# A change to a kernel

A Trainium2 kernel in raw Bass for eight cores. Each change is traced through the code before it is run; then its result is given, and at the end why.

## The inputs

From the reference program:

~~~python
D_MODEL = 1024
BATCH = 1
SEQ = 1024
DEPTH = 1
CHUNK = 64
N_MEM = 256
RMS_EPS = 1e-6
NEG_INF = -1e30
D_FF = 2816
ML_HEADS = 4
ML_DV = D_MODEL // 8
ML_DQK = ML_DV // 2
ML_V_W = ML_HEADS * ML_DV
ML_QK_W = ML_HEADS * ML_DQK
CONV_W = 4
SW_QHEADS = 8
SW_KVHEADS = 2
SW_DH = 64
SW_Q_W = SW_QHEADS * SW_DH
SW_KV_W = SW_KVHEADS * SW_DH
WINDOW = 128
WIN_CHUNKS = WINDOW // CHUNK
ROPE_THETA = 500000.0
ROT_DIM = SW_DH // 4
MX_HEADS = 4
MX_DH = 128
MX_W = MX_HEADS * MX_DH
N_BRANCH = 3
IN_SIZES = (ML_QK_W, ML_QK_W, ML_V_W, ML_HEADS, ML_HEADS, ML_V_W,
            SW_Q_W, SW_KV_W, SW_KV_W, MX_W, N_BRANCH * D_MODEL)
IN_TOTAL = int(sum(IN_SIZES))
IN_SPLITS = [int(s) for s in np.cumsum(IN_SIZES)[:-1]]
kernel_name = "hybrid_mlstm_swa_memattn_macaron"
~~~

The reference program's inputs, by name, type and shape, before any split over the cores:

~~~text
x: float32 [1, 1024, 1024]
mem: float32 [1, 256, 1024]
positions: int32 [1, 1024]
ffn1_norm: float32 [1, 1024]
ffn1_w_in: float32 [1, 1024, 5632]
ffn1_w_out: float32 [1, 2816, 1024]
mix_norm: float32 [1, 1024]
mem_norm: float32 [1, 1024]
w_in: float32 [1, 1024, 5896]
b_gate: float32 [1, 3072]
ml_conv_q: float32 [1, 4, 256]
ml_conv_k: float32 [1, 4, 256]
ml_b_i: float32 [1, 4]
ml_b_f: float32 [1, 4]
ml_out_norm: float32 [1, 512]
sw_q_norm: float32 [1, 64]
sw_k_norm: float32 [1, 64]
sw_sinks: float32 [1, 8]
mx_w_kv: float32 [1, 1024, 1024]
mx_q_norm: float32 [1, 128]
mx_k_norm: float32 [1, 128]
w_br_ml: float32 [1, 512, 1024]
w_br_sw: float32 [1, 512, 1024]
w_br_mx: float32 [1, 512, 1024]
w_out: float32 [1, 1024, 1024]
ffn2_norm: float32 [1, 1024]
ffn2_w_in: float32 [1, 1024, 5632]
ffn2_w_out: float32 [1, 2816, 1024]
~~~

## The kernel

This version passes the check below. Parts that the changes do not touch are left out, as marked.

~~~python
import math
from contextlib import ExitStack
import numpy as np
import concourse.bass as bass
from concourse import mybir
F32 = mybir.dt.float32
F32R = mybir.dt.float32r
I32 = mybir.dt.int32
ALU = mybir.AluOpType
ACT = mybir.ActivationFunctionType
AX = mybir.AxisListType
CORES = 8
P = 128
D = 1024
KD = D // P
T = 1024
HT = T // 2
# ... lines 18 to 26 left out
WIN = 192
# ... lines 28 to 32 left out
NGATE = 6
# ... lines 34 to 43 left out
B_V = B_MEM + 8
B_CQ = B_V + 4
# ... lines 46 to 49 left out
B_MO = B_MQ + 2
B_GATE = B_MO + 4
B_BR = B_GATE + 4 * NGATE
B_OUT = B_BR + 12
B_FFN2 = B_OUT + 8
NB = B_FFN2 + 6 * FG
RAWS, RAWS_OWN, RAWS2 = 4, 8, 17
UNITS_HELD = 4
SPLITS, SPLITS2 = 4, 3
# ... lines 59 to 73 left out
PI_IN = 3.1415925
def win_block(g):
    return B_FFN2 + 4 * g + 2 * max(g - 2, 0)
# ... lines 77 to 92 stand in the diff
def split_index(n):
    i = SPLIT_AT[n]
    if n < B_FFN2:
# ... lines 96 to 102 stand in the diff
FACTOR = {P1: A11, P2: A12, P4: A22}
FIRST_ORDER = (P1, P2, P5, P6, P3, P7, P4)
ORDER = (P1, P5, P6, P7, P2, P3, P4)
# ... lines 106 to 127 left out
UNIT = {_u: _j for _j, _u in enumerate(UNITS)}
# ... lines 129 to 137 left out
OUT_BANK = {P1: 4, P5: 0, P2: 4, P4: 0, P7: 4, P6: 0, P3: 4}
# ... lines 139 to 197 left out
def build(nc, xT, xrows, memT, pos, ceil_d, neg_d, wts, cols_d, const_d, sel_d, bg_d, out):
    with ExitStack() as top:
        def sem(name):
            return top.enter_context(nc.semaphore(name))
        def era(side):
            st = ExitStack()
            def sb(name, shape, dt=F32):
                return st.enter_context(nc.sbuf_tensor(name, shape, dt, side=side))
            return st, sb
# ... lines 207 to 210 left out
        base, sb = era("left")
# ... lines 212 to 214 left out
        over, sb_over = era("left")
# ... lines 216 to 229 left out
        e0, sb = era("left")
        over, sb_over = era("left")
        hs_free = sb_over("hs_free", [P, 7, 4, HT])
        over.close()
        hs_hi = sb("hs_hi", [P, 7, 4, HT], F32R)
        over, sb_over = era("left")
        hs_sums = sb_over("hs_sums", [P, 7, 4, HT])
        over.close()
        hs_lo = sb("hs_lo", [P, 7, 4, HT], F32R)
        e0.close()
        e3, sb = era("left")
        third, fourth = ([sb(f"{n}_{part}", [P, 1024], F32R)[:, :] for part in ("hi", "lo")] for n in ("third", "fourth"))
        whi, wlo = ([x[:, 2 * i:2 * i + 2, :].rearrange("p a b -> p (a b)") for i in range(2)] + [third[o], fourth[o]]
                    for o, x in enumerate((unit_his, unit_los)))
# ... lines 244 to 250 left out
        em_, sb = era("left")
        mh_hi = sb("mh_hi", [P, KD, NMEM], F32R)
        mh_lo = sb("mh_lo", [P, KD, NMEM], F32R)
# ... lines 254 to 261 stand in the diff
        es_, sb = era("left")
        sq = sb("sq", [P, 4, HT])
        acc = sb("acc", [P, 2, HT])
        mem_sqs = sb("mem_sqs", [P, KD * NMEM])
        mem_rs = sb("mem_rs", [P, NMEM])
        es_.close()
        eh.close()
        eo, sb = era("left")
        o_hi = sb("o_hi", [P, KD, P], F32R)
        o_lo = sb("o_lo", [P, KD, P], F32R)
        sel_r = sb("sel_r", [NGATE, NGATE * P], F32R)[:, :]
        bg_hi, bg_lo = (sb(n, [NGATE, HT], F32R)[:, :] for n in ("bg_hi", "bg_lo"))
        raw += [sb(f"raw{RAWS + i}", [P, 1024]) for i in range(RAWS_OWN)]
        right, sb = era("right")
        to_line(sb, "right_edge", LINE - TOP % LINE)
        e1, sb = era("right")
        x1 = sb("x1", [P, KD, T])
        e2m, sb = era("right")
        memx = sb("memx", [P, KD, NMEM])
        e2m.close()
        e2f, sb = era("right")
        sa = sb("sa", [P, 2, HT])
        uf = sb("uf", [P, 2, 2, HT])
        e2u, sb = era("right")
        over, sb_over = era("right")
        us_free = sb_over("us_free", [P, 7, HT])
        over.close()
        us_hi = sb("us_hi", [P, 7, HT], F32R)
        over, sb_over = era("right")
# ... lines 291 to 296 left out
        e2u.close()
        e2f.close()
        e1.close()
        ex, sb = era("right")
        x_tok = sb("x_tok", [P, D])
        m0, sb = era("right")
# ... lines 303 to 312 left out
        r1, sb = era("right")
# ... lines 314 to 318 left out
        r1.close()
        r2, sb = era("right")
        sel = sb("sel", [NGATE, 8 * P])
        bg = sb("bg", [NGATE, HT])
        negrow = sb("negrow", [1, 2 * P])
# ... lines 324 to 330 stand in the diff
        v_win = sb("v_win", [P, 2, P])
        p_mx = sb("p_mx", [P, MXH, NMEM])
        pt_mx = sb("pt_mx", [P, 2 * MXH, P])
        p_sw = sb("p_sw", [P, SWH, P])
# ... lines 335 to 341 stand in the diff
        m_sw, nb_sw, sum_sw, ri_sw, es_in, es = (sb(n, [P, SWH]) for n in ("m_sw", "nb_sw", "sum_sw", "ri_sw", "es_in", "es"))
        r2.close()
# ... lines 344 to 351 stand in the diff
        f_sa = sb("f_sa", [P, 2, FW])
        f_u = sb("f_u", [P, 2, FW])
        whi += [sb(f"whi{SPLITS + i}", [P, 1024], F32R)[:, :] for i in range(SPLITS2)]
        wlo += [sb(f"wlo{SPLITS + i}", [P, 1024], F32R)[:, :] for i in range(SPLITS2)]
# ... lines 356 to 359 left out
        e2, sb = era("right")
        raw += [sb(f"raw{RAWS + i}", [P, 1024]) for i in range(RAWS_OWN, RAWS2)]
        e2.close()
        ex.close()
        right.close()
        ez.close()
        eo.close()
        el.close()
        e3.close()
        base.close()
        def flat(ap):
            return ap.rearrange("p a b -> p (a b)")
# ... lines 372 to 376 left out
        ktok_flat = flat(ktok[:, :, :])
# ... lines 378 to 381 left out
        h_own_parts = [(slice(0, 5), p_mxf[:, 0:5 * WIN].rearrange("p (k n) -> p k n", k=5)),
# ... lines 383 to 402 left out
        bank = [pair[i // 2][:, (i % 2) * HT:(i % 2 + 1) * HT] for i in range(8)]
        raw_loaded = [sem(f"raw_loaded{i}") for i in range(RAWS + RAWS2)]
        hi_by = {e: sem(f"hi_by_{e}") for e in ("pool", "act")}
        lo_by = {e: sem(f"lo_by_{e}") for e in ("pool", "dve")}
        block_done = sem("block_done")
        unit_sum, unit_hi, unit_ready, unit_done, copied, summed = (
            sem(n) for n in ("unit_sum", "unit_hi", "unit_ready", "unit_done", "products_copied", "products_summed"))
        ssq_ready, rms1_ready, rs1_ready, rows_ready = (sem(n) for n in ("ssq_ready", "rms1_ready", "rs1_ready", "rows_ready"))
        hs_filled, hs_kept, hs_used, hs_last, hs_rounded, hs_ready = (
            sem(n) for n in ("hs_filled", "hs_kept", "hs_used", "hs_last", "hs_rounded", "hs_ready"))
        const_in, cols_in, own_in = (
            sem(n) for n in ("const_in", "cols_in", "own_in"))
        x_in = [sem(f"x_in{i}") for i in range(NT)]
        out_done = sem("out_done")
        mem_sq, mem_sum, mem_rms, mem_h, mem_hi, mem_ready = (
            sem(n) for n in ("mem_sq", "mem_sum", "mem_rms", "mem_h", "mem_hi", "mem_ready"))
        h_hi_ready, h_ready, sq_ready, sq_used, sum_ready, rms_ready, rs_ready = (
            sem(n) for n in ("h_hi_ready", "h_ready", "sq_ready", "sq_used", "sum_ready", "rms_ready", "rs_ready"))
        a_silu, uf_ready, u_hi_ready, u_ready, o_full, x_added = (
            sem(n) for n in ("a_silu", "uf_ready", "u_hi_ready", "u_ready", "o_full", "x_added"))
        xt_turned, xt_copied, k_copied = (
            sem(n) for n in ("xt_turned", "xt_copied", "k_copied"))
        z_ready, z_soft, w_arg, rws_arg, rows_exp, cw_turned, cwt_ready = (
            sem(n) for n in ("z_ready", "z_soft", "w_arg", "rws_arg", "rows_exp", "cw_turned", "cwt_ready"))
        own_scaled, own_hi = sem("own_scaled"), sem("own_hi")
        conv_done, k_silu, r1_done = (sem(n) for n in ("conv_done", "k_silu", "r1_done"))
        c_squared, c_sum, c_rms, ck_ready, cv_ready = (
            sem(n) for n in ("c_squared", "c_sum", "c_rms", "ck_ready", "cv_ready"))
        v_full, v_used, kt_turned, kt_copied, state_done, cst_ready = (
            sem(n) for n in ("v_full", "v_used", "kt_turned", "kt_copied", "state_done", "cst_ready"))
        cq_squared, sk_squared, sq_scaled, sq_squared, sv_copied = (
            sem(n) for n in ("cq_squared", "sk_squared", "sq_scaled", "sq_squared", "sv_copied"))
        k_sum, k_rms, k_norm, k_swap, k_ready, stats_done, rq_rms = (
            sem(n) for n in ("k_sum", "k_rms", "k_norm", "k_swap", "k_ready", "stats_done", "rq_rms"))
        sin_arg, rope_ready, q_swap, q_ready = (sem(n) for n in ("sin_arg", "rope_ready", "q_swap", "q_ready"))
# ... lines 438 to 458 stand in the diff
            sem(n) for n in ("f_silu", "f_prod", "f_turned", "f_ut_hi", "f_ut", "f_out", "y_ready"))
        dve_own, act_own = sem("dve_own"), sem("act_own")
        block = top.enter_context(nc.Block())
        def half(t):
            return slice(t * HT, (t + 1) * HT)
        def loaded(n):
            return raw_loaded[raw_slot(n)], 16 * LOADS[n]
        def raw_of(n):
            return raw[raw_slot(n)]
        def split_signal(n):
            return lo_by[lo_engine(n)], LO_COUNT[n]
        def split_slot(n):
            s = split_index(n)[0]
            return whi[s], wlo[s]
        def split_hi(eng, n):
            before = split_index(n)[1]
            if before is not None:
                eng.wait_ge(block_done, before + 1)
            else:
                eng.wait_ge(unit_done, IN_DONE + 2 * max(SPLIT_AT[n] - 1, 0))
            eng.wait_ge(*loaded(n))
            w, r = split_slot(n)[0][:, :], raw_of(n)[:, :]
            if hi_engine(n) == "act":
                eng.activation(w, r, ACT.Copy).then_inc(hi_by["act"], 1)
            else:
                eng.tensor_scalar(w, r, 1.0, 0.0, ALU.mult, ALU.add).then_inc(hi_by["pool"], 1)
        def split_lo(eng, n):
# ... lines 486 to 488 left out
            if n != B_K:
                eng.tensor_tensor(lo[:, :], raw_of(n)[:, :], hi[:, :], ALU.subtract).then_inc(done, 1)
            else:
                wide_hi, wide_raw = (w.rearrange("p (k n) -> p k n", k=KD) for w in (hi[:, :], raw_of(n)[:, :]))
                eng.tensor_tensor(wide_hi[:, :, 64:100], wide_raw[:, :, 0:36], wide_hi[:, :, 0:36], ALU.subtract).then_inc(done, 1)
        def act_splits(act, first, end):
            for n in range(first, end):
                if is_split(n) and hi_engine(n) == "act":
                    split_hi(act, n)
        def dve_splits(dve, first, end):
            for n in range(first, end):
                if is_split(n) and lo_engine(n) == "dve":
                    split_lo(dve, n)
# ... lines 502 to 558 left out
        def round_unit(eng, j):
# ... lines 560 to 567 left out
            eng.activation(unit_slot(j)[0], unit_whole(j), ACT.Copy).then_inc(unit_hi, 1)
        def rest_unit(eng, j):
            eng.wait_ge(unit_hi, j + 1)
            eng.tensor_tensor(unit_slot(j)[1], unit_whole(j), unit_slot(j)[0], ALU.subtract).then_inc(unit_ready, 1)
# ... lines 572 to 601 left out
        def split_x(eng, o):
            k, t = BY_HALF[o]
            eng.wait_ge(h_hi_ready, o + 1)
            eng.scalar_tensor_tensor(h_lo[:, k, half(t)], x1[:, k, half(t)], col("mix", k), h_hi[:, k, half(t)],
                                     ALU.mult, ALU.subtract).then_inc(h_ready, 1)
        @block.sync
        def _(sp):
            def load_first(m):
                if m >= RAWS:
                    sp.wait_ge(*first_split(m - RAWS))
                sp.dma_start(raw[m % RAWS][:, :], wts[m]).then_inc(raw_loaded[m % RAWS], 16)
            def load(n):
                if n >= B_FFN2 + RAWS + RAWS2:
# ... lines 615 to 624 stand in the diff
                    sp.wait_ge(h_own_ready, 1)
                elif n >= RAWS:
                    m = n - RAWS
                    sp.wait_ge(*(split_signal(m) if is_split(m) else (block_done, m + 1)))
                else:
                    sp.wait_ge(*first_split(FIRST + n - RAWS))
                sp.dma_start(raw_of(n)[:, :], wts[FIRST + n]).then_inc(raw_loaded[raw_slot(n)], 16)
            def load_rows(j):
                sp.dma_start(x_rows[:, j, :], xrows[j]).then_inc(x_in[j], 16)
            sp.dma_start(cols[:, :], cols_d).then_inc(cols_in, 16)
# ... lines 635 to 642 left out
            sp.wait_ge(hs_filled, len(FILLS))
            for k in range(KD):
                sp.dma_start(x1[:, k, :], xT[:, k, :]).then_inc(x_in[k], 16)
            for m in range(RAWS, FIRST):
                load_first(m)
            sp.wait_ge(unit_done, UNIT["in", NF - 1, P5] + 1)
            sp.dma_start(cst[:, :], const_d).then_inc(const_in, 16)
            for n in range(RAWS):
                load(n)
            sp.wait_ge(u_ready, len(U_READY))
            sp.dma_start(memx[:, :, :], memT).then_inc(cols_in, 16)
            for n in LOAD_ORDER[RAWS:]:
                load(n)
            for i in range(2):
                sp.wait_ge(y_ready, i + 1)
                sp.dma_start(out[:, half(i)], y_out[:, half(i)]).then_inc(out_done, 16)
            sp.wait_ge(out_done, 32)
        @block.gpsimd
        def _(pool):
# ... lines 662 to 667 left out
            def last_operand(k):
                pool.wait_ge(hs_ready, k + 1)
                first, second = hs_sums[:, P4, k, :], hs_sums[:, P6, k, :]
                pool.tensor_tensor(first, first, second, ALU.subtract).then_inc(hs_last, 1)
# ... lines 672 to 707 left out
        def _(pe):
            def passes(dst, w_hi, w_lo, m_hi, m_lo, first, last):
                pe.matmul(dst, w_hi, m_hi, start=first, stop=False)
                pe.matmul(dst, w_hi, m_lo, start=False, stop=False)
                return pe.matmul(dst, w_lo, m_hi, start=False, stop=last)
# ... lines 713 to 715 left out
            def row_weight(n, c):
                hi, lo = split_slot(n)
                return hi[:, half(c)], lo[:, half(c)]
# ... lines 719 to 742 left out
            def part_of_product(tile, i, k):
                hi, lo = unit_slot(UNIT["in", tile, i])
                w = slice(k * P, (k + 1) * P)
                dst = bank[product_bank(tile, i)]
# ... lines 747 to 796 left out
            def product_out(p, i):
# ... lines 798 to 801 left out
                for d in range(4):
# ... lines 803 to 811 left out
                    dst = bank[OUT_BANK[i] + d]
# ... lines 813 to 922 left out
            for b in range(4):
# ... lines 924 to 939 left out
                for late in {0: (), 1: (0, 1)}.get(b, (b,)):
                    for c in range(2):
                        mm = values(late, c, NT - 1)
                    mm.then_inc(block_done, 1)
            def own_group(into, first, n, first_token, tokens):
                pe.wait_ge(*loaded(n))
                pe.wait_ge(v_used, V_BANK.index(into) + 1)
                dst = bank[into][:, first:first + tokens]
# ... lines 948 to 950 left out
                mm.then_inc(block_done, 1)
# ... lines 952 to 957 left out
            pe.wait_ge(h_own_ready, 1)
# ... lines 959 to 969 left out
            pe.wait_ge(*loaded(n))
# ... lines 971 to 974 left out
            mm.then_inc(block_done, 1)
# ... lines 976 to 986 left out
            pe.matmul(bank[1][:, 256:256 + WIN], blk64, k_sq, start=True, stop=True).then_inc(k_sum, 1)
# ... lines 988 to 997 left out
            pe.matmul(bank[6][:, 256:256 + WIN], perm, k_win[:, :], start=True, stop=True).then_inc(k_swap, 1)
            def gate_group(g):
                dst = bank[g % 2]
# ... lines 1001 to 1005 left out
                    pe.wait_ge(own_scaled, 3)
                for part in (bg_hi, bg_lo):
# ... lines 1008 to 1020 stand in the diff
            pe.wait_ge(*mo_done)
            pe.wait_ge(ck_ready, 1)
# ... lines 1023 to 1027 left out
            pe.matmul(bank[3], perm, flat(q_sw[:, :, :]), start=True, stop=True).then_inc(q_swap, 1)
            gate_group(1)
            def turn_mx(first, end):
                pe.wait_ge(*mx_prob)
# ... lines 1032 to 1053 left out
            pe.wait_ge(*sw_prob)
# ... lines 1055 to 1057 left out
            pe.wait_ge(*mx_pt)
# ... lines 1059 to 1068 left out
            pe.wait_ge(*mq_ready)
# ... lines 1070 to 1074 left out
            pe.wait_ge(*sw_pt)
# ... lines 1076 to 1088 left out
            pe.wait_ge(*sc_ready)
            pe.wait_ge(*qd_ready)
            pe.wait_ge(*y_c_done)
# ... lines 1092 to 1094 left out
            pe.wait_ge(*y_b_done)
# ... lines 1096 to 1098 left out
                               start=False, stop=h == 3, skip_group_check=True)
            mm.then_inc(ml_by_pe, 1)
            gate_group(5)
# ... lines 1102 to 1108 stand in the diff
                for t in range(2):
# ... lines 1110 to 1119 stand in the diff
                if t == 0:
                    pe.wait_ge(*t_arg)
                for k in range(4):
                    mm = pe.transpose(bank[6 + t][:, k * P:(k + 1) * P], mg[:, t, k * P:(k + 1) * P], ident)
                mm.then_inc(mt_turned, 1)
            def turn_x2(t):
                pe.wait_ge(x2_ready, t + 1)
                for k in range(4):
                    mm = pe.transpose(bank[6 + t][:, k * P:(k + 1) * P], x_tok[:, (4 * t + k) * P:(4 * t + k + 1) * P], ident)
                mm.then_inc(h2_turned, 1)
# ... lines 1130 to 1141 stand in the diff
            def project(q):
                for c in range(2):
                    n = wout_block(q) + c
                    pe.wait_ge(*split_signal(n))
                    if c == 0:
                        pe.wait_ge(f_ut, q + 1)
                    for t in range(2):
                        mm = passes(bank[6 + t], ut_hi[:, q % 2, c, :], ut_lo[:, q % 2, c, :], *row_weight(n, t),
# ... lines 1150 to 1152 left out
                    mm.then_inc(block_done, 1)
# ... lines 1154 to 1160 left out
            for g in range(FG):
                if g >= 4:
                    pe.wait_ge(f_prod, g - 3)
                for b in range(4):
                    n = win_block(g) + b
                    pe.wait_ge(*split_signal(n))
# ... lines 1167 to 1171 left out
                    mm.then_inc(block_done, 1)
# ... lines 1173 to 1184 left out
        def _(act):
# ... lines 1186 to 1197 left out
            def keep_fill(f):
# ... lines 1199 to 1201 left out
                if col == 0:
                    act.activation(hs_hi[:, (P1, P2)[k // 4], k % 4, :], b, ACT.Copy, scale=gain).then_inc(hs_kept, 1)
                elif k < 4:
                    act.activation(hs_sums[:, P7, k, :], b, ACT.Copy, scale=gain).then_inc(hs_kept, 1)
# ... lines 1206 to 1373 left out
            act.wait_ge(block_done, B_V + 4)
            act.wait_ge(h_own_ready, 1)
            for k, own in h_own_parts:
                act.activation(o_hi[:, k, :], own[:, :, WIN - P:WIN], ACT.Copy).then_inc(own_hi, 1)
            act.wait_ge(own_in, 64)
            act.activation(sel_r, sel[:, 0:NGATE * P], ACT.Copy).then_inc(own_hi, 1)
            act.activation(bg_hi, bg[:, :], ACT.Copy).then_inc(own_hi, 1)
            act.wait_ge(block_done, B_CQ + 4)
# ... lines 1382 to 1384 left out
            act.activation(ktok_flat[:, 0:8 * P], wide[3], ACT.Copy).then_inc(kt_copied, 1)
            act.wait_ge(block_done, B_SK + 1)
            act.activation(k_win[:, :], bank[1][:, 0:WIN], ACT.Copy)
            act.activation(k_sq, bank[1][:, 0:WIN], ACT.Square).then_inc(sk_squared, 1)
            act.wait_ge(kt_turned, 2)
            act.activation(ktok_flat[:, 8 * P:2 * NPRE * P], wide[3][:, 0:(2 * NPRE - 8) * P], ACT.Copy).then_inc(kt_copied, 1)
            act.wait_ge(sq_scaled, 1)
            act.activation(sq_sq, bank[2], ACT.Square).then_inc(sq_squared, 1)
            act.wait_ge(block_done, B_SV + 1)
            act.activation(flat(v_win[:, :, :]), bank[3][:, 0:2 * P], ACT.Copy).then_inc(sv_copied, 1)
# ... lines 1395 to 1398 left out
            act.activation(k_rstd, bank[1][:, 256:256 + WIN], ACT.Sqrt, bias=col("eps"), scale=1.0 / 64).then_inc(k_rms, 1)
            act.wait_ge(mq_conv, 2)
            act.activation(ml_q[:, :, :], q_acc, ACT.Silu).then_inc(ml_by_act, 1)
            act_splits(act, *G(0, 0, 2))
            act.wait_ge(block_done, B_MO + 4)
            act.activation(flat(y_a[:, :, :]), bank[5], ACT.Sigmoid).then_inc(ml_by_act, 1)
            act_splits(act, *G(0, 2, 4))
            def gate(g):
                act.wait_ge(block_done, B_GATE + 4 * g + 4)
                act.activation(gates[:, g, :], bank[g % 2], ACT.Sigmoid).then_inc(gate_done, 1)
            act_splits(act, *G(1, 0, 3))
            gate(0)
            act.wait_ge(*mx_bias)
# ... lines 1412 to 1414 left out
            ins.then_inc(mx_by_act, 1)
            act_splits(act, *G(1, 3, 4))
            act_splits(act, *G(2, 0, 3))
            gate(1)
            act.wait_ge(*mx_turned)
            act.activation(pt_mxf, wide[2], ACT.Copy).then_inc(mx_by_act, 1)
            act.wait_ge(*sw_bias)
# ... lines 1422 to 1426 left out
            ins.then_inc(sw_by_act, 1)
            act_splits(act, *G(2, 3, 4))
            act_splits(act, *G(3, 0, 3))
            gate(2)
# ... lines 1431 to 1442 stand in the diff
            act.activation(ml_e, ml_e, ACT.Exp).then_inc(ml_by_act, 1)
            act_splits(act, *G(4, 3, 4))
            act_splits(act, *G(5, 0, 3))
            gate(4)
            act.wait_ge(*numden)
            chain(act.activation(num_sb, bank[2], ACT.Copy))
# ... lines 1449 to 1462 stand in the diff
                act.activation(h2_hi[:, 4 * t:4 * t + 4, :], h2_f[:, 4 * t:4 * t + 4, :], ACT.Copy).then_inc(h2_hi_ready, 1)
                act.activation(y_out[:, half(t)], x_tok[:, half(t)], ACT.Square, accum_out=h2_ms[:, t:t + 1]).then_inc(ms2_ready, 1)
            act.wait_ge(ms2_ready, 3)
            act.activation(norm_s[:, 0:1], norm_s[:, 1:2], ACT.Sqrt, bias=col("eps"), scale=1.0 / D).then_inc(rms2_ready, 1)
            def copy_u(q):
                act.wait_ge(f_turned, q + 1)
                if q >= 2:
                    act.wait_ge(block_done, wout_block(q - 2) + 2)
                act.activation(flat(ut_hi[:, q % 2, :, :]), bank[4 + q % 2][:, 0:FW], ACT.Copy).then_inc(f_ut_hi, 1)
            for g in range(FG):
                n = win_block(g)
                act_splits(act, *splits_of(g))
                act.wait_ge(block_done, n + 4)
# ... lines 1476 to 1482 left out
            act_splits(act, NB - 2, NB)
            copy_u(FG - 1)
        @block.vector
        def _(dve):
# ... lines 1487 to 1491 left out
            def turn_x():
                for q in (Q_T1, Q_T2):
                    for d in range(4):
# ... lines 1495 to 1497 left out
                        dve.tensor_tensor(part, one, two, ALU.subtract).then_inc(x_added, 1)
            def turn_back():
                for q in (Q_T1, Q_T2):
                    for d in range(4):
                        whole, part = quadrant(Q_E, d), quadrant(q, d)
                        dve.wait_ge(x_added, X_OUT)
                        dve.tensor_tensor(part, whole, part, ALU.subtract if q == Q_T1 else ALU.add).then_inc(x_added, 1)
# ... lines 1505 to 1693 left out
            dve.wait_ge(block_done, B_K + 1)
# ... lines 1695 to 1701 left out
            dve.sem_inc(z_ready, 1)
            chain(dve.scalar_tensor_tensor(irow[:, :], irow[:, :], col("bi", 0, 0, 4), mrow[:, :], ALU.add, ALU.add))
            def copy_k(f):
                for t in range(2):
                    dve.wait_ge(block_done, B_K + f + 2)
# ... lines 1707 to 1726 left out
            chain(dve.tensor_tensor(rws[:, 0, :], lrow[:, OWN:T], mrow[:, OWN:T], ALU.subtract))
# ... lines 1728 to 1742 left out
            chain(dve.tensor_copy(flat(cwt[:, :, :]), bank[4][:, 0:NT * MLH]))
# ... lines 1744 to 1746 left out
            for k, own in h_own_parts:
                ins = dve.tensor_tensor(own, h_hi[:, k, T - WIN:T], h_lo[:, k, T - WIN:T], ALU.add)
            chain(ins)
            last = rs2[:, 1, HT - WIN:HT].unsqueeze(1)
# ... lines 1751 to 1757 stand in the diff
            chain(dve.scalar_tensor_tensor(gains[:, 1:2], col("mxq"), float(P) ** -0.5, col("mxk"), ALU.mult, ALU.mult))
            dve.wait_ge(c_rms, 1)
            chain(dve.reciprocal(c_rstd, c_rstd))
            dve.wait_ge(c_squared, 1)
            dve.scalar_tensor_tensor(flat(ck[:, :, :]), flat(ck[:, :, :]), gains[:, 1:2], c_rstd, ALU.mult, ALU.mult).then_inc(ck_ready, 1)
# ... lines 1763 to 1765 left out
            for table, turn in ((rope_s, 0.0), (rope_c, 0.25)):
                chain(dve.tensor_scalar(turns, angle, 1.0 / (2 * math.pi), turn, ALU.mult, ALU.add))
                chain(dve.tensor_scalar(turns, turns, ROUND, ROUND, ALU.add, ALU.subtract))
# ... lines 1769 to 1780 left out
            for t in range(NT):
# ... lines 1782 to 1787 left out
                else:
                    dve.wait_ge(block_done, B_V + 4)
                    dve.tensor_scalar(flat(vs[:, :, :]), bank[V_BANK[t]], rst[:, t:t + 1], None, ALU.mult).then_inc(v_used, 1)
            for k, own in h_own_parts:
                dve.wait_ge(own_hi, 1 if k.start == 0 else 2)
                dve.tensor_tensor(o_lo[:, k, :], own[:, :, WIN - P:WIN], o_hi[:, k, :], ALU.subtract).then_inc(own_scaled, 1)
            dve.wait_ge(own_hi, 4)
            dve.tensor_tensor(bg_lo, bg[:, :], bg_hi, ALU.subtract).then_inc(own_scaled, 1)
            dve.wait_ge(block_done, B_SQ + 4)
            dve.tensor_scalar(flat(q_sw[:, :, :]), bank[2], gains[:, 0:1], None, ALU.mult).then_inc(sq_scaled, 1)
            dve.wait_ge(block_done, B_MQ + 2)
# ... lines 1799 to 1814 left out
            dve.wait_ge(*mq_silu)
            dve.tensor_scalar(ml_q[:, :, :], ml_q[:, :, :], 64 ** -0.5, None, ALU.mult).then_inc(ml_by_dve, 1)
# ... lines 1817 to 1831 left out
            dve.wait_ge(*mo_done)
# ... lines 1833 to 1836 left out
            dve.scalar_tensor_tensor(nb_mx[:, :], m_mx[:, :], -1.0, rq[:, 0:4], ALU.mult, ALU.mult).then_inc(mx_by_dve, 1)
            dve.wait_ge(q_swap, 1)
            own_s, own_c = (t[:, WIN - P:WIN].unsqueeze(1).broadcast_to([P, 4, P]) for t in (rope_s, rope_c))
# ... lines 1840 to 1843 left out
            dve_splits(dve, *G(1, 2, 4))
            dve.wait_ge(*mx_exp)
            chain(dve.reciprocal(ri_mx[:, :], sum_mx[:, :]))
            dve.tensor_tensor(p_mx[:, :, :], p_mx[:, :, :], ri_mx[:, :].unsqueeze(2).broadcast_to([P, MXH, NMEM]), ALU.mult
                              ).then_inc(mx_by_dve, 1)
            dve_splits(dve, *G(2, 0, 3))
# ... lines 1850 to 1856 left out
            dve.tensor_tensor(es_in[:, :], sink, m_sw[:, :], ALU.subtract).then_inc(sw_by_dve, 1)
            dve_splits(dve, *G(2, 3, 4))
            dve.wait_ge(*sw_exp)
            chain(dve.tensor_tensor(sum_sw[:, :], sum_sw[:, :], es[:, :], ALU.add))
            chain(dve.reciprocal(ri_sw[:, :], sum_sw[:, :]))
            dve.tensor_tensor(p_sw[:, :, :], p_sw[:, :, :], ri_sw[:, :].unsqueeze(2).broadcast_to([P, SWH, P]), ALU.mult
                              ).then_inc(sw_by_dve, 1)
            dve_splits(dve, *G(3, 0, 3))
            dve.wait_ge(*kq_done)
# ... lines 1866 to 1871 stand in the diff
                ins = dve.tensor_scalar(ml_e[:, h * P:(h + 1) * P], bank[6][:, h * P:(h + 1) * P], cwt[:, NT - 1, h:h + 1], 0.0, ALU.add, ALU.min)
            ins.then_inc(ml_by_dve, 1)
# ... lines 1874 to 1893 stand in the diff
            for t in range(2):
                dve.wait_ge(block_done, B_BR + 4 + 2 * t + 2)
                gated_product(mg[:, t, :], 4 + t, bank[4 + t])
# ... lines 1897 to 1905 stand in the diff
                dve.wait_ge(block_done, B_OUT + 4 * t + 4)
                dve.tensor_tensor(x_tok[:, half(t)], x_tok[:, half(t)], bank[t], ALU.add).then_inc(x2_ready, 1)
                dve.wait_ge(h2_turned, t + 1)
                dve.tensor_tensor(h2_f[:, 4 * t:4 * t + 4, :], by_tile(bank[6 + t]),
                                  gain[:, 4 * t:4 * t + 4].unsqueeze(2).broadcast_to([P, 4, P]), ALU.mult).then_inc(h2_gain, 1)
                dve.wait_ge(h2_hi_ready, t + 1)
                dve.tensor_tensor(h2_lo[:, 4 * t:4 * t + 4, :], h2_f[:, 4 * t:4 * t + 4, :], h2_hi[:, 4 * t:4 * t + 4, :], ALU.subtract
# ... lines 1913 to 1918 left out
            def split_ut(q):
                dve.wait_ge(f_ut_hi, q + 1)
                dve.tensor_tensor(flat(ut_lo[:, q % 2, :, :]), bank[4 + q % 2][:, 0:FW], flat(ut_hi[:, q % 2, :, :]), ALU.subtract).then_inc(f_ut, 1)
            for g in range(FG):
                dve_splits(dve, *splits_of(g))
# ... lines 1924 to 1930 left out
            dve_splits(dve, NB - 2, NB)
            split_ut(FG - 1)
            for t in range(2):
                if t == 0:
                    dve.wait_ge(f_out, 1)
                else:
                    dve.wait_ge(block_done, NB)
                dve.scalar_tensor_tensor(y_out[:, half(t)], bank[6 + t], 0.5, x_tok[:, half(t)], ALU.mult, ALU.add).then_inc(y_ready, 1)
# ... lines 1939 to 2057 left out
~~~

## The check

Each version is built for the chip and then run in the instruction-level simulator with its race detector on. The run must end, and the outputs must be finite and agree with the reference within bounds. A version can fail by a data race, a semaphore race, a deadlock, NaN or inf, wrong values, a read of memory that it has not written, or a refusal by the build. The simulator fills memory that was never written with NaN and refuses most reads of bytes that still belong to an earlier tile.

## Change 1, to the kernel above

~~~diff
--- before.py
+++ after.py
@@ -77,16 +77,14 @@
 def wout_block(q):
     return B_FFN2 + 4 * min(q + 3, FG) + 2 * q
 def is_split(n):
-    if n < B_CQ:
-        return True
-    if B_GATE <= n < B_BR:
-        return (n - B_GATE) % 4 < 3
-    return n >= B_FFN2
+    return n < B_CQ or n >= B_GATE
 SPLIT_BLOCKS = [_b for _b in range(NB) if is_split(_b)]
 SPLIT_AT = {_b: _i for _i, _b in enumerate(SPLIT_BLOCKS)}
 def hi_engine(n):
     return "pool" if n < B_MEM + 4 else "act"
 def lo_engine(n):
+    if B_BR <= n < B_FFN2:
+        return ("dve", "pool")[(n - B_BR) % 2]
     return "pool" if n < B_CQ or n < B_FFN2 and SPLIT_AT[n] % 3 == 2 else "dve"
 def raw_slot(n):
     return (FIRST + n) % RAWS if n < B_FFN2 else (RAWS + n - B_FFN2) % (RAWS + RAWS2)
@@ -96,7 +94,10 @@
         return SPLITS - 1 - i % SPLITS, SPLIT_BLOCKS[i - SPLITS] if i >= SPLITS else None
     i -= SPLIT_AT[B_FFN2]
     slots = SPLITS + SPLITS2
-    return (SPLITS + i) % slots, n - slots if i >= slots else B_BR - 1
+    s = (SPLITS + i) % slots
+    if i >= slots:
+        return s, n - slots
+    return s, B_BR - 1 if s >= SPLITS else max(m for m in SPLIT_BLOCKS[:SPLIT_AT[B_FFN2]] if split_index(m)[0] == s)
 A_ROWS, B_ROWS = 0, 1
 A11, A12, A21, A22 = ((which, k) for which in (A_ROWS, B_ROWS) for k in range(2))
 P1, P2, P5, P6, P7, P3, P4 = range(7)
@@ -254,8 +255,8 @@
         em_.close()
         el, sb = era("left")
         gates = sb("gates", [P, NGATE, HT])
-        y_c = sb("y_c", [P, 4, P])
-        y_b = sb("y_b", [P, 4, P])
+        y_c = sb("y_c_lo", [P, 4, P], F32R)
+        y_b = sb("y_b_lo", [P, 4, P], F32R)
         eh, sb = era("left")
         h_hi = sb("h_hi", [P, KD, T], F32R)
         h_lo = sb("h_lo", [P, KD, T], F32R)
@@ -324,7 +325,6 @@
         q_mx = sb("q_mx", [P, 4, P])
         q_sw = sb("q_sw", [P, 4, P])
         q_rot = sb("q_rot", [P, 4, P])
-        h_67 = sb("h_67", [P, 2, P])
         k_win = sb("k_win", [P, WIN])
         rope_c = sb("rope_c", [P, WIN])
         rope_s = sb("rope_s", [P, WIN])
@@ -335,7 +335,10 @@
         pt_sw = sb("pt_sw", [P, SWH, P])
         ml_q = sb("ml_q", [P, 2, P])
         ks = sb("ks", [P, MLH, P])
-        y_a = sb("y_a", [P, 4, P])
+        over, sb_over = era("right")
+        y_a = sb_over("y_a", [P, 4, P])
+        over.close()
+        y_a_lo = sb("y_a_lo", [P, 4, P], F32R)
         gains = sb("gains", [P, 2])
         rq = sb("rq", [P, 12])
         m_mx, nb_mx, sum_mx, ri_mx = (sb(n, [P, MXH]) for n in ("m_mx", "nb_mx", "sum_mx", "ri_mx"))
@@ -344,8 +347,14 @@
         m0.close()
         ez, sb = era("left")
         mg = sb("mg", [P, 2, HT])
-        mtmp = sb("mtmp", [P, 2, HT])
-        mt = sb("mt", [P, KD, P])
+        over, sb_over = era("left")
+        mtmp = sb_over("mtmp", [P, 2, HT])
+        over.close()
+        mt_lo = sb("mt_lo", [P, KD, P], F32R)
+        mt_hi = sb("mt_hi", [P, KD, P], F32R)
+        over, sb_over = era("left")
+        y_hi = sb_over("y_hi", [P, 3, 4, P], F32R)
+        over.close()
         h2_f = sb("h2_f", [P, KD, P])
         h2_hi = sb("h2_hi", [P, KD, P], F32R)
         h2_lo = sb("h2_lo", [P, KD, P], F32R)
@@ -438,21 +447,21 @@
         mx_by_pe, mx_by_act, mx_by_dve = sem("mx_by_pe"), sem("mx_by_act"), sem("mx_by_dve")
         sw_by_pe, sw_by_act, sw_by_dve = sem("sw_by_pe"), sem("sw_by_act"), sem("sw_by_dve")
         mx_scores, mx_turned, mx_out = ((mx_by_pe, i) for i in (1, 2, 3))
-        mx_exp, mx_pt, y_c_done = ((mx_by_act, i) for i in (1, 2, 3))
-        mx_bias, mx_prob = ((mx_by_dve, i) for i in (1, 2))
+        mx_exp, mx_pt, y_c_hi = ((mx_by_act, i) for i in (1, 2, 3))
+        mx_bias, mx_prob, y_c_done = ((mx_by_dve, i) for i in (1, 2, 3))
         sw_scores, sw_turned, sw_out = ((sw_by_pe, i) for i in (1, 2, 3))
-        sw_exp, sw_pt, y_b_done = ((sw_by_act, i) for i in (1, 2, 3))
-        sw_bias, sw_prob = ((sw_by_dve, i) for i in (1, 2))
+        sw_exp, sw_pt, y_b_hi = ((sw_by_act, i) for i in (1, 2, 3))
+        sw_bias, sw_prob, y_b_done = ((sw_by_dve, i) for i in (1, 2, 3))
         gate_done = sem("gate_done")
         mq_conv, ks_ready = sem("mq_conv"), sem("ks_ready")
         ml_by_pe = sem("ml_by_pe")
         ml_by_act = sem("ml_by_act")
         ml_by_dve = sem("ml_by_dve")
         kq_done, b_rows, numden, ms_done = ((ml_by_pe, i) for i in range(1, 5))
-        mq_silu, mo_done, em_copied, e_exp, den_abs, d2_ready, t_root = ((ml_by_act, i) for i in range(1, 8))
-        mq_ready, qd_ready, e_arg, sc_ready, dn_ready, t_arg, y_a_done = ((ml_by_dve, i) for i in range(1, 8))
-        gated, mt_turned, mt_ready, x2_ready, h_own_ready = (
-            sem(n) for n in ("gated", "mt_turned", "mt_ready", "x2_ready", "h_own_ready"))
+        mq_silu, mo_done, em_copied, e_exp, den_abs, d2_ready, t_root, y_a_hi = ((ml_by_act, i) for i in range(1, 9))
+        mq_ready, qd_ready, e_arg, sc_ready, dn_ready, t_arg, y_a_made, y_a_done = ((ml_by_dve, i) for i in range(1, 9))
+        gated, mt_turned, mt_rounded, mt_ready, x2_ready, h_own_ready = (
+            sem(n) for n in ("gated", "mt_turned", "mt_rounded", "mt_ready", "x2_ready", "h_own_ready"))
         ms2_ready, rms2_ready, ffn2_rs_ready, h2_turned, h2_gain, h2_hi_ready, h2_ready = (
             sem(n) for n in ("ms2_ready", "rms2_ready", "ffn2_rs_ready", "h2_turned", "h2_gain", "h2_hi_ready", "h2_ready"))
         f_silu, f_prod, f_turned, f_ut_hi, f_ut, f_out, y_ready = (
@@ -615,10 +624,10 @@
                     m = n - RAWS - RAWS2
                     sp.wait_ge(*(split_signal(m) if is_split(m) else (block_done, m + 1)))
                 elif n >= B_FFN2 + RAWS2:
-                    sp.wait_ge(block_done, B_FFN2)
+                    sp.wait_ge(*split_signal(max(m for m in range(B_OUT, B_FFN2) if raw_slot(m) == raw_slot(n))))
                 elif n >= B_FFN2 + RAWS_OWN:
                     for signal in (((kt_turned, 2), (ks_ready, 1)), ((kt_turned, 2), (ks_ready, 1)), (mx_scores,), (mx_out,),
-                                   (y_a_done,))[min(n - B_FFN2 - RAWS_OWN, 4)]:
+                                   (y_a_made,))[min(n - B_FFN2 - RAWS_OWN, 4)]:
                         sp.wait_ge(*signal)
                 elif n >= B_FFN2:
                     sp.wait_ge(block_done, B_V + 4)
@@ -1008,13 +1017,10 @@
                     pe.matmul(dst, sel_r[:, g * P:(g + 1) * P], part, start=part is bg_hi, stop=False)
                 for b in range(4):
                     n = B_GATE + 4 * g + b
-                    pe.wait_ge(*(split_signal(n) if is_split(n) else loaded(n)))
+                    pe.wait_ge(*split_signal(n))
                     for c in range(2):
                         k = 2 * b + c
-                        if is_split(n):
-                            mm = passes(dst, o_hi[:, k, :], o_lo[:, k, :], *row_weight(n, c), False, False)
-                        else:
-                            mm = pe.matmul(dst, h_67[:, c, :], raw_of(n)[:, half(c)], start=False, stop=c == 1)
+                        mm = passes(dst, o_hi[:, k, :], o_lo[:, k, :], *row_weight(n, c), False, k == KD - 1)
                     mm.then_inc(block_done, 1)
             gate_group(0)
             pe.wait_ge(mq_conv, 2)
@@ -1102,7 +1108,7 @@
             pe.wait_ge(*den_abs)
             pe.wait_ge(*em_copied)
             pe.matmul(bank[6], ones, sqn, start=True, stop=True).then_inc(ml_by_pe, 1)
-            for i, (y, y_done) in enumerate(((y_c, y_c_done), (y_b, y_b_done), (y_a, y_a_done))):
+            for i, (y, y_done) in enumerate(((y_c, y_c_done), (y_b, y_b_done), (y_a_lo, y_a_done))):
                 pe.wait_ge(*y_done)
                 if i == 1:
                     pe.wait_ge(gate_done, NGATE)
@@ -1110,10 +1116,10 @@
                     dst = bank[(4, 0, 2)[i] + t]
                     for p in range(2):
                         n = B_BR + 4 * i + 2 * t + p
-                        pe.wait_ge(*loaded(n))
+                        pe.wait_ge(*split_signal(n))
                         for c in range(2):
                             k = 2 * p + c
-                            mm = pe.matmul(dst, y[:, k, :], raw_of(n)[:, half(c)], start=k == 0, stop=k == 3)
+                            mm = passes(dst, y_hi[:, i, k, :], y[:, k, :], *row_weight(n, c), k == 0, k == 3)
                         mm.then_inc(block_done, 1)
             for t in range(2):
                 pe.wait_ge(gated, t + 1)
@@ -1130,12 +1136,12 @@
             for t in range(2):
                 for p in range(4):
                     n = B_OUT + 4 * t + p
-                    pe.wait_ge(*loaded(n))
+                    pe.wait_ge(*split_signal(n))
                     for c in range(2):
                         k = 2 * p + c
                         if t == 0 and k % 4 == 0:
                             pe.wait_ge(mt_ready, k // 4 + 1)
-                        mm = pe.matmul(bank[t], mt[:, k, :], raw_of(n)[:, half(c)], start=k == 0, stop=k == KD - 1)
+                        mm = passes(bank[t], mt_hi[:, k, :], mt_lo[:, k, :], *row_weight(n, c), k == 0, k == KD - 1)
                     mm.then_inc(block_done, 1)
                     if t == 1 and p == 1:
                         turn_x2(0)
@@ -1431,12 +1437,12 @@
             act.wait_ge(*sw_turned)
             act.activation(flat(pt_sw[:, :, :]), wide[3], ACT.Copy).then_inc(sw_by_act, 1)
             act.wait_ge(*mx_out)
-            act.activation(flat(y_c[:, :, :]), bank[2], ACT.Copy).then_inc(mx_by_act, 1)
+            act.activation(flat(y_hi[:, 0, :, :]), bank[2], ACT.Copy).then_inc(mx_by_act, 1)
             act_splits(act, *G(3, 3, 4))
             act_splits(act, *G(4, 0, 3))
             gate(3)
             act.wait_ge(*sw_out)
-            act.activation(flat(y_b[:, :, :]), bank[3], ACT.Copy).then_inc(sw_by_act, 1)
+            act.activation(flat(y_hi[:, 1, :, :]), bank[3], ACT.Copy).then_inc(sw_by_act, 1)
             act.wait_ge(*b_rows)
             act.activation(em_sb, bank[7], ACT.Copy).then_inc(ml_by_act, 1)
             act.wait_ge(*e_arg)
@@ -1449,14 +1455,21 @@
             act.activation(sqn, num_sb, ACT.Square)
             act.activation(dabs, bank[3], ACT.Abs).then_inc(ml_by_act, 1)
             act_splits(act, *G(5, 3, 4))
+            act_splits(act, B_BR, B_BR + 3)
             gate(5)
+            act_splits(act, B_BR + 3, B_BR + 4)
             act.wait_ge(*dn_ready)
             act.activation(em_sb, em_sb, ACT.Square, scale=EPS ** 0.5).then_inc(ml_by_act, 1)
             act.wait_ge(*t_arg)
             act.activation(t_sb, t_sb, ACT.Sqrt).then_inc(ml_by_act, 1)
+            act_splits(act, B_BR + 4, B_BR + 9)
+            act.wait_ge(*y_a_made)
+            act.activation(flat(y_hi[:, 2, :, :]), flat(y_a[:, :, :]), ACT.Copy).then_inc(ml_by_act, 1)
+            act_splits(act, B_BR + 9, B_OUT + 3)
             for t in range(2):
                 act.wait_ge(mt_turned, t + 1)
-                act.activation(flat(mt[:, 4 * t:4 * t + 4, :]), bank[6 + t], ACT.Copy).then_inc(mt_ready, 1)
+                act.activation(flat(mt_hi[:, 4 * t:4 * t + 4, :]), bank[6 + t], ACT.Copy).then_inc(mt_rounded, 1)
+            act_splits(act, B_OUT + 3, B_FFN2)
             act_splits(act, B_FFN2, B_FFN2 + 6)
             for t in range(2):
                 act.wait_ge(h2_gain, t + 1)
@@ -1751,7 +1764,7 @@
             for k, own in h_own_parts:
                 ins = dve.tensor_tensor(own, own, last.broadcast_to([P, k.stop - k.start, WIN]), ALU.mult)
             chain(ins)
-            dve.tensor_copy(h_67[:, :, :], h_own_parts[1][1][:, 1:3, WIN - P:WIN]).then_inc(h_own_ready, 1)
+            dve.sem_inc(h_own_ready, 1)
             dve.wait_ge(k_silu, 2)
             dve.sem_inc(r1_done, 1)
             chain(dve.tensor_scalar(gains[:, 0:1], col("swq"), 64 ** -0.5, None, ALU.mult))
@@ -1866,6 +1879,8 @@
             dve.wait_ge(cst_ready, 1)
             dve.tensor_tensor(qd, ml_q[:, :, :], by_tile(bank[4][:, 0:2 * P]), ALU.mult).then_inc(ml_by_dve, 1)
             dve_splits(dve, *G(3, 3, 4))
+            dve.wait_ge(*y_c_hi)
+            dve.tensor_tensor(flat(y_c[:, :, :]), bank[2], flat(y_hi[:, 0, :, :]), ALU.subtract).then_inc(mx_by_dve, 1)
             dve_splits(dve, *G(4, 0, 3))
             dve.wait_ge(*b_rows)
             for h in range(MLH):
@@ -1874,20 +1889,28 @@
             dve.wait_ge(*e_exp)
             chain(dve.tensor_tensor(by_tile(ml_e), by_tile(ml_e), mask.unsqueeze(1).broadcast_to([P, MLH, P]), ALU.mult))
             dve.tensor_tensor(ml_e, ml_e, bank[5], ALU.mult).then_inc(ml_by_dve, 1)
+            dve.wait_ge(*y_b_hi)
+            dve.tensor_tensor(flat(y_b[:, :, :]), bank[3], flat(y_hi[:, 1, :, :]), ALU.subtract).then_inc(sw_by_dve, 1)
             dve_splits(dve, *G(4, 3, 4))
             dve_splits(dve, *G(5, 0, 3))
             dve.wait_ge(*den_abs)
             dve.wait_ge(*em_copied)
             dve.tensor_tensor(em_sb, em_sb, dabs, ALU.max).then_inc(ml_by_dve, 1)
             dve_splits(dve, *G(5, 3, 4))
+            dve_splits(dve, B_BR, B_BR + 4)
             dve.wait_ge(*ms_done)
             dve.wait_ge(*d2_ready)
             chain(dve.scalar_tensor_tensor(t_sb, bank[6], 1.0 / P, em_sb, ALU.mult, ALU.add))
             dve.tensor_scalar(t_sb, t_sb, 2.0 ** -116, 2.0 ** 117, ALU.max, ALU.min).then_inc(ml_by_dve, 1)
+            dve_splits(dve, B_BR + 4, B_BR + 8)
             dve.wait_ge(*t_root)
             chain(dve.reciprocal(t_sb, t_sb))
             chain(dve.tensor_tensor(num_sb, num_sb, t_sb, ALU.mult))
             dve.tensor_tensor(flat(y_a[:, :, :]), flat(y_a[:, :, :]), num_sb, ALU.mult).then_inc(ml_by_dve, 1)
+            dve_splits(dve, B_BR + 8, B_BR + 10)
+            dve.wait_ge(*y_a_hi)
+            dve.tensor_tensor(flat(y_a_lo[:, :, :]), flat(y_a[:, :, :]), flat(y_hi[:, 2, :, :]), ALU.subtract).then_inc(ml_by_dve, 1)
+            dve_splits(dve, B_BR + 10, B_OUT)
             def gated_product(dst, gate, src):
                 return dve.tensor_tensor(dst, gates[:, gate, :], src, ALU.mult)
             dve.wait_ge(gate_done, NGATE)
@@ -1897,9 +1920,15 @@
                 chain(gated_product(mtmp[:, t, :], 2 + t, bank[t]))
                 chain(dve.tensor_tensor(mg[:, t, :], mg[:, t, :], mtmp[:, t, :], ALU.add))
             for t in range(2):
+                dve_splits(dve, B_OUT + 2 * t, B_OUT + 2 * t + 2)
                 dve.wait_ge(block_done, B_BR + 8 + 2 * t + 2)
                 chain(gated_product(mtmp[:, t, :], t, bank[2 + t]))
                 dve.tensor_tensor(mg[:, t, :], mg[:, t, :], mtmp[:, t, :], ALU.add).then_inc(gated, 1)
+            for t in range(2):
+                dve.wait_ge(mt_rounded, t + 1)
+                dve.tensor_tensor(flat(mt_lo[:, 4 * t:4 * t + 4, :]), bank[6 + t], flat(mt_hi[:, 4 * t:4 * t + 4, :]), ALU.subtract
+                                  ).then_inc(mt_ready, 1)
+            dve_splits(dve, B_OUT + 4, B_FFN2)
             dve_splits(dve, B_FFN2, B_FFN2 + 6)
             gain = row_of("ffn2")
             for t in range(2):
~~~

### Trace

1. Hunks in order.
 - `is_split`: every block from `B_GATE` up is split.
 - `lo_engine`: blocks `B_BR..B_FFN2-1` alternate dve and pool.
 - `split_index`: of the first seven FFN2 splits, those in slots 4 to 6 wait for `B_BR-1`, and those in slots 0 to 3 wait for that slot's last pre-FFN2 user.
 - `y_c`, `y_b` become F32R rests; `h_67` goes; `y_a_lo` lies over `y_a`; `mt_lo` lies over `mtmp`; `mt_hi` is added; `y_hi` lies over `h2_f` and part of `h2_hi`.
 - Semaphore steps `y_c_hi`, `y_b_hi`, `y_a_hi`, `y_a_made` and the semaphore `mt_rounded` are added.
 - SP: FFN2 loads reusing raw slots 0 to 3 wait for a split signal; others wait for `y_a_made`.
 - PE: gates, branches and out-projection use `passes` with split weights.
 - ACT and DVE: hi copies, rests and splits of `B_BR..B_FFN2-1` are inserted.

2. Space. Left: `mt_lo` takes the 4096 bytes of `mtmp`, `mt_hi` the 4096 of the former `mt`, and `y_hi` (3·4·128·4 = 6144) fits under `h2_f` and `h2_hi` (8192 together). Right: 1024 bytes leave with `h_67`. Nothing grows.

3. Does the moved `y_a_made` free bytes still in use? From the start of `r2`, `y_a` now begins at 4096+2048+1024+6144+2304+1024+4·4096+1024+2048 = 36096. The nine late raw tiles take 36864 bytes from the end of `x_tok`, and all of `m0` lies between. Its lines 303 to 312 are left out; any `m0` of 768 bytes or more keeps `y_a_lo` clear of the tiles. That much is likely, since the first late raws wait on `kt_turned`, `mx_scores` and `mx_out`, but the printed lines do not prove it.

4. Do `y_c` and `y_b` race in PSUM? ACT copies `bank[2]` into `y_hi[0]` and increments `mx_by_act` to 3. DVE waits `y_c_hi`, subtracts from `bank[2]` and increments `mx_by_dve` to 3, the new `y_c_done`. PE still has `pe.wait_ge(*y_c_done)` and `pe.wait_ge(*y_b_done)` before the later products in banks 2 and 3. The PSUM page's bank rule is kept, because the two readers are ordered by semaphore.

5. `y_a`: DVE makes it and increments `ml_by_dve` to 7; ACT rounds it into `y_hi[2]`, `ml_by_act` 8; DVE subtracts in place into `y_a_lo`, `ml_by_dve` 8, and PE waits `y_a_done`. The tuples count to `range(1, 9)` on both sides, which agrees. Input and output start at the same address with the same 4-byte elements, so each element is read before it is replaced.

6. Overlay `mt_lo` on `mtmp`: the write for half t follows `mt_rounded`, which follows PE's transpose, which follows `gated` t+1, incremented by the last reader of `mtmp[:, t, :]`. The chain is closed by `pe.wait_ge(gated, t + 1)`. `h2_f` overwrites `y_hi` only after `h2_turned`, which PE issues after all branch blocks.

7. Branch splits. With four slots, split `B_BR+j` waits `block_done` for block `B_BR+j-4`. First: `B_BR`, `+1`, `+2` wait for `B_BR-3`, `B_BR-2`, `B_BR-1`, inside gate group 5, before ACT's `gate(5)`. `B_BR+3` waits for `B_BR`, placed after `gate(5)`, which waits the same value. Middle: `B_BR+8` waits `B_BR+5`; block `B_BR+4` needs `gate_done` of 6, already given by `gate(5)`, and a DVE rest issued after `t_arg`, before DVE waits `t_root`; ACT issues `t_root` before these splits. No cycle there.

8. Out-projection splits up to the transposes. `B_OUT+2` waits `block_done` of `B_BR+11`; block `B_BR+10` needs its rest from `dve_splits(dve, B_BR + 10, B_OUT)`, issued before the gated loops. ACT then gives `mt_rounded` for both halves and DVE gives `mt_ready`. `B_OUT+3` waits `B_BR+12`, already reached by then. `B_OUT+4` to `+7` wait for blocks `B_OUT+0` to `+3`, which are PE's t = 0 blocks. These advance.

9. Now the FFN2 splits, `act_splits(act, B_FFN2, B_FFN2 + 6)`. For i = 0, 1, 2 the slots are 4, 5, 6, and the wait is `block_done` ≥ `B_BR`. For i = 3, 4, 5, `(4 + i) % 7` gives slots 0, 1, 2, and the wait is on the last earlier user of that slot. Earlier slots run `SPLITS - 1 - i % SPLITS`, so the last four splits, `B_OUT+4` to `B_OUT+7`, hold the four slots once each. The last two, `B_OUT+6` and `B_OUT+7`, hold two different slots, and only slot 3 is outside {0, 1, 2}. So at least one of the three waits needs `block_done` ≥ `B_OUT+7` or `B_OUT+8`, whatever `SPLIT_AT` is.

10. Can PE get to block `B_OUT+6` meanwhile? PE's loop has, after block `B_OUT+5` (t = 1, p = 1), `turn_x2(0)`, whose first line is `pe.wait_ge(x2_ready, t + 1)`, that is `x2_ready` ≥ 1. Blocks `B_OUT+6` and `+7` are issued only after that wait, since it stands in PE's own stream.

11. Who gives `x2_ready`? Only DVE: after `dve.wait_ge(block_done, B_OUT + 4 * t + 4)`, the add into `x_tok` has `.then_inc(x2_ready, 1)`. In DVE's stream this loop stands after `dve_splits(dve, B_OUT + 4, B_FFN2)` and `dve_splits(dve, B_FFN2, B_FFN2 + 6)`. For `n >= B_FFN2`, `lo_engine` returns "dve", since neither the new range nor `n < B_FFN2` applies. So DVE must do all six rests first.

12. Does a rest wait for its hi part? The opening lines of `split_lo` (486 to 488) are left out. The rest reads `hi`, which ACT writes, and `hi_by["act"]` is incremented for that purpose; without such a wait the read would be unordered. Granting it, DVE stands at the rest of one of `B_FFN2+3` to `+5`, waiting for ACT.

13. The ring closes: ACT's `split_hi` waits `eng.wait_ge(block_done, before + 1)` for `B_OUT+6` or `B_OUT+7`; PE waits for `x2_ready` 1 before those blocks; DVE would give it only after the rest that waits for ACT. Could pool or SP break it? Neither increments `x2_ready`, and `block_done` is incremented by PE alone in the printed code. Before the change these six splits waited only for `B_BR-1`, so the same order of streams was free of this ring.

14. Remaining place: SP's `split_signal(max(...))` for `B_FFN2+17` to `+20` names rests of `B_OUT` blocks, which finish before the ring forms. It adds nothing to the stop.

15. Weighing. The data paths of steps 4 to 6 are ordered by printed waits, and step 3 is only a small uncertainty over hidden sizes. The ring of steps 9 to 13 does not depend on timing or on the exact slot phase. The forecast is that the run stops with PE in `turn_x2(0)`, ACT in an FFN2 `split_hi` and DVE in the matching rest.

Verdict before the run: it deadlocks (chance of passing: 4 in 100).

### Result

The version deadlocked.

~~~text
DeadlockException: Deadlock detected!
simulate(): machine quiescent with 47 timeline(s) still parked — deadlock:
  core 0 I-10414: parked on SemWait { wait: SyncWait { sync_type: semaphore, id: 122, ant_name: Some("hi_by_act"), wait_mode: sem_ge_imm, wait_value: Some(57), wait_reg: None }, receive_overhead_ns: 7 }
  core 0 I-10625: parked on SemWait { wait: SyncWait { sync_type: semaphore, id: 96, ant_name: Some("barrier_Pool_Activation_PE_DVE_SP_gather"), wait_mode: sem_ge_imm, wait_value: Some(4), wait_reg: None }, receive_overhead_ns: 8 }
  core 0 I-413: parked on SemWait { wait: SyncWait { sync_type: semaphore, id: 124, ant_name: Some("lo_by_dve"), wait_mode: sem_ge_imm, wait_value: Some(31), wait_reg: None }, receive_overhead_ns: 0 }
[cut]
~~~

## Trying a fix

Steps 9 to 13 found it. `hi_by_act` 57 (8 + 24 + 12 + 8 + 5) and `lo_by_dve` 31 (16 + 10 + 5) both name `B_FFN2+4`; the message is cut. Splits `+3` to `+5` must follow the `x2_ready` loop on ACT and DVE; slots stay guarded.

~~~diff
--- before.py
+++ after.py
@@ -1471,5 +1471,5 @@
                 act.activation(flat(mt_hi[:, 4 * t:4 * t + 4, :]), bank[6 + t], ACT.Copy).then_inc(mt_rounded, 1)
             act_splits(act, B_OUT + 3, B_FFN2)
-            act_splits(act, B_FFN2, B_FFN2 + 6)
+            act_splits(act, B_FFN2, B_FFN2 + 3)
             for t in range(2):
                 act.wait_ge(h2_gain, t + 1)
@@ -1478,4 +1478,5 @@
             act.wait_ge(ms2_ready, 3)
             act.activation(norm_s[:, 0:1], norm_s[:, 1:2], ACT.Sqrt, bias=col("eps"), scale=1.0 / D).then_inc(rms2_ready, 1)
+            act_splits(act, B_FFN2 + 3, B_FFN2 + 6)
             def copy_u(q):
                 act.wait_ge(f_turned, q + 1)
@@ -1930,5 +1931,5 @@
                                   ).then_inc(mt_ready, 1)
             dve_splits(dve, B_OUT + 4, B_FFN2)
-            dve_splits(dve, B_FFN2, B_FFN2 + 6)
+            dve_splits(dve, B_FFN2, B_FFN2 + 3)
             gain = row_of("ffn2")
             for t in range(2):
@@ -1946,4 +1947,5 @@
             dve.reciprocal(norm_s[:, 0:1], norm_s[:, 0:1]).then_inc(ffn2_rs_ready, 1)
             dve.wait_ge(ffn2_rs_ready, 1)
+            dve_splits(dve, B_FFN2 + 3, B_FFN2 + 6)
             def split_ut(q):
                 dve.wait_ge(f_ut_hi, q + 1)
~~~

Before the moved splits, DVE gives `x2_ready` twice and ACT gives `h2_hi_ready` twice, so PE can finish `B_OUT+6` and `B_OUT+7`. The first three splits use slots 4 to 6 and wait only for `B_BR-1`. Order and counts on each semaphore stay, and no space changes. The left-out waits near the `h2` norm, and hidden buffers such as `y_out` that may lie over `mt_lo`, are the remaining risk. A pass is likely. Chance of passing: 84 in 100.

The patched version passed the check.

The patched version passed in the simulator and was not run on a chip. It cures the ring with more order than needed. "must follow the `x2_ready` loop on ACT and DVE" is too strong, and so is "twice": `turn_x2(0)` needs only `x2_ready` 1, and the second `x2_ready` itself waits for `block_done` of `B_OUT+8`, that is, for block `B_OUT+7`. By the printed lines it was enough on DVE to move the three rests behind the first `x2_ready` add. ACT's splits could have stayed, because DVE gives that add without waiting for them, and PE then finishes the blocks that ACT waits for. Neither stream's moves were tested alone.

## Why change 1 failed

The version deadlocks in a ring of ACT, DVE and PE.

The rule is in the code: in each stream a wait holds all that follows. So on DVE the rest of a split whose slot is freed by `B_OUT+6` or `+7` may not stand before the `x2_ready` add that PE needs to reach them, because that rest waits for ACT's rounding, and the rounding waits for PE. The passing kernel had the same order of streams, and its wait for `B_BR - 1` protected it.

A chip would hang too (not run); the Trainium skill's page on debugging hangs lists unsatisfiable semaphore waits as a cause.

The trace in hindsight. The forecast was right, by the real cause. Steps 9 to 11 decided it and hold.

Whatever the phase of `SPLIT_AT`, one of `B_FFN2+3` to `+5` sticks. A stop at `+4` fits slot 1 being last used by `B_OUT+7`.

Step 12 rested on left-out lines; the parked wait for the rounding likely settles it. Step 3 rested on hidden `m0` sizes; the patched version keeps that layout and passes, which settles it for the simulator only. That PE stood in `turn_x2(0)` is likely, and the pass after the splits were moved behind the `x2_ready` adds supports it.

To carry over. When a ring slot's reuse wait is moved to a later user's completion, check on each in-order engine stream that neither the instruction with that wait nor one that depends on it stands before the work the later user itself needs. Here DVE's rest stood before the `x2_ready` add.
